# A change to a kernel

A Trainium2 kernel in raw Bass. Each change is traced through the code before it is run; then its result is given, and at the end why.

## The inputs

From the reference program:

~~~python
D_MODEL = 1024
BATCH = 1
SEQ = 256
DEPTH = 1
GRID_W = 64
CTX_LEN = 256
RET_HEADS = 8
RET_QK_DIM = 128
RET_V_DIM = 256
RET_QK = RET_HEADS * RET_QK_DIM
RET_V = RET_HEADS * RET_V_DIM
RET_CHUNK = 128
ROPE_BASE = 10000.0
CONV_DIM = D_MODEL
CONV_WIDTH = 31
N_BRANCHES = 2
N_GROUPS = 4
EXPERTS_PER_GROUP = 8
N_EXPERTS = N_GROUPS * EXPERTS_PER_GROUP
EXPERT_TOP_K = 2
EXPERT_FF = 512
LN_EPS = 1e-5
ALPHA = (2.0 * DEPTH) ** 0.25
BETA = (8.0 * DEPTH) ** -0.25
Q_OFF = 0
K_OFF = Q_OFF + RET_QK
V_OFF = K_OFF + RET_QK
G_OFF = V_OFF + RET_V
GLU_OFF = G_OFF + RET_V
GATE_OFF = GLU_OFF + 2 * CONV_DIM
IN_COLS = GATE_OFF + N_BRANCHES * D_MODEL
DEPTH_2 = 2
N_MIXERS = 2
RMS_EPS = 1e-6
GMLP_EXPAND = 2
GMLP_WIDTH = GMLP_EXPAND * D_MODEL
GMLP_CHUNK = 128
GMLP_GROUPS = 8
GMLP_GROUP_WIDTH = GMLP_WIDTH // GMLP_GROUPS
HEAD_DIM = 64
HEADS_PER_GROUP = D_MODEL // HEAD_DIM
DILATED_GROUPS = ((128, 1), (512, 4), (2048, 16))
N_DIL_GROUPS = len(DILATED_GROUPS)
def setup_inputs(seed=0):
    out = dict(first_inputs(seed))
    for name, value in second_inputs(seed + 1).items():
        if name != "x":
            out[name + "_2"] = value
    return out
def setup_inputs(seed=0):
    import zlib
    import numpy as np
    out = dict(_drawn_inputs(seed))
    spreads = {}
    factors = {'b_ada': 5.249,
     'b_in': 8.0,
     'conv_dw_b': 8.0,
     'conv_ln_g': 26.051,
     'conv_ln_b': 49.476,
     'b_conv_out': 32.61,
     'b_mix_out': 21.913,
     'b_router_grp': 22.998,
     'b_router_exp': 28.041,
     'a_ln_b_2': 5.443,
     'ret_decay_fwd': 3.601,
     'ret_decay_bwd': 3.572,
     'ln1_b': 2.957,
     'ln2_b': 3.235}
    for name, (base, spread) in spreads.items():
        noise = np.random.default_rng([zlib.crc32(name.encode()), seed]).standard_normal(out[name].shape)
        drawn = base * np.exp(spread * noise) if base else spread * noise
        out[name] = __import__('jax').numpy.asarray(drawn.astype(out[name].dtype))
    for name, factor in factors.items():
        out[name] = (out[name] * factor).astype(out[name].dtype)
    return out
~~~

## The kernel

This version passes the check below. Parts that the changes do not touch are left out, as marked.

~~~python
from contextlib import ExitStack
import numpy as np
import concourse.bass as bass
from concourse import mybir
F32 = mybir.dt.float32
F32R = mybir.dt.float32r
ALU = mybir.AluOpType
ACT = mybir.ActivationFunctionType
AX_X = mybir.AxisListType.X
P = 128
T = 256
NT = T // P
D = 1024
KC = D // P
W = 512
HALF_K = 512
UC = HALF_K // P
H = 8
DK = 128
DV = 256
# ... lines 21 to 28 left out
HD = 64
DIL = 3
LN_EPS = 1e-5
RMS_EPS = 1e-6
ALPHA = 2.0 ** 0.25
RING = 6
ARENA = 53200 - RING * UC * W
FLAG_AT = 16512
RING_AT = FLAG_AT + 32
ARENA_AT = RING_AT + 4 * RING * UC * W
# ... lines 39 to 44 stand in the diff
VCOLS = [4, 5, 6, 7]
QCOLS = [0, 1]
GCOLS = [8, 9, 10, 11]
GATECOLS = [16, 17, 18, 19]
BCOLS = list(range(12)) + [12, 13, 14, 15, 18, 19, 16, 17]
BKIND = (["q", "q", "k", "k", "v", "v"] * 2) + ["q", "q", "k", "k", "z", "z", "v", "v"]
BGROUP = [0] * 6 + [1] * 6 + [2] * 8
BIDX = [0, 1] * 10
def attention_slots():
    after = {t: [] for t in range(20)}
# ... lines 55 to 64 stand in the diff
        def S(name):
            if name not in sems:
                sems[name] = ctx.enter_context(nc.semaphore(name))
            return sems[name]
        arena = nc.alloc_sbuf_tensor_at("arena", [P, ARENA], F32, offset=ARENA_AT)
        at = [0]
        def carve(*shape, on=None):
            n = int(np.prod(shape))
            o = at[0] if on is None else on
            if on is None:
                at[0] += n
                assert at[0] <= ARENA, at[0]
            v = arena[:, o:o + n]
            if len(shape) == 2:
                v = v.rearrange("p (a b) -> p a b", a=shape[0])
            if len(shape) == 3:
                v = v.rearrange("p (a b c) -> p a b c", a=shape[0], b=shape[1])
            if len(shape) == 4:
                v = v.rearrange("p (a b c d) -> p a b c d", a=shape[0], b=shape[1], c=shape[2])
            return v, o
        def single_pass(name, *shape, on=None):
            return nc.alloc_sbuf_tensor_at(name, [P] + list(shape), F32R, offset=RING_AT if on is None else ARENA_AT + 4 * on)
        ring = nc.alloc_sbuf_tensor_at("ring", [P, RING, UC, W], F32, offset=RING_AT)
        aux, _ = carve(AUXN, W)
        x, _ = carve(NT, D)
        XT, o_XT = carve(16, T)
        XT2, o_XT2 = carve(8, T)
# ... lines 92 to 100 left out
        consts, o_cn = carve(3 * NT * T + 2 * T + 2 * NT * P + 4 * NT * HD + DIL * 2 * P + P)
        small, o_sm = carve(836)
        conv, _ = carve(KC, T, on=o_ml)
        cz, _ = carve(NT, D, on=o_zp)
        mod_ctx, _ = carve(2048, on=o_S)
        z_tok, _ = carve(2, NT, W, on=o_S + 2048)
        roped, _ = carve(2, NT, W, on=o_XT2)
        o_lo, _ = carve(NT, 4 * DV, on=o_kc)
        o_hi, _ = carve(NT, 4 * DV, on=o_XT2)
        sg, _ = carve(NT, H * DV, on=o_vc)
        gates, _ = carve(NT, 2048, on=o_v)
        mod_tail, _ = carve(4096, on=o_S)
        u_lat, _ = carve(NT, D, on=o_v)
        u_ctx, _ = carve(NT, D, on=o_v + 2048)
        x_ctx, _ = carve(NT, D, on=o_vc)
        s_lat, _ = carve(KC, P, on=o_qT)
        s_ctx, _ = carve(KC, P, on=o_kT)
# ... lines 118 to 151 left out
        ps = ctx.enter_context(nc.psum_tensor("ps", [P, 8, W], F32))
        def pair(p):
            return ps[:, 2 * p:2 * p + 2, :]
        units = []
        first = {}
# ... lines 157 to 169 left out
        n_before = len(units)
        first["moe"] = n_before
        n_moe = 6 * NE
        units += [None] * n_moe
        stream("a", a["a_w_in_2"][0], [4, 5, 6, 7, 0, 1, 2, 3, 8, 9, 10, 11], 2)
# ... lines 175 to 180 stand in the diff
            w = a["w_exp_gate"] if kind == "gate" else a["w_exp_up"]
            return w[0, bass.ds(e, 1), HALF_K * j:HALF_K * (j + 1), :].rearrange("e (k p) c -> p (e k) c", p=P)
        def end_of(name, t, nk=2):
            return first[name] + (t + 1) * nk
# ... lines 185 to 187 left out
        def bring(key, vec, unit):
            row_of[key] = len(rows)
            rows.append(vec)
            row_after.setdefault(unit, []).append(len(rows) - 1)
        def vec(name, c, i=0):
            return a[name][i:i + 1, W * c:W * (c + 1)]
# ... lines 194 to 278 left out
        take("moe_y0", 2)
        take("moe_y1", 3)
        for c in range(2):
            bring(("ln2_g", c), vec("ln2_g", c), first["a"])
            bring(("ln2_b", c), vec("ln2_b", c), first["a"])
        for c in range(2):
            bring(("pre0", c), vec("norm_pre_2", c, 0), first["a"] + 5)
        for c in range(2):
            take_side(("aT", c))
        for t in range(8):
            take_main(("a", t))
        for c in range(4):
            bring(("a_ln_g", c), vec("a_ln_g_2", c), first["a"] + (8 if c < 2 else 14))
            bring(("a_ln_b", c), vec("a_ln_b_2", c), first["a"] + (8 if c < 2 else 14))
# ... lines 293 to 334 left out
        def freed(ins, key):
            ins.then_inc(S("pair_free%d" % plan[key][0]), 1)
        def buf(key):
            return pair(plan[key][0])
        def heads_T(t, tt):
            return slice(4 * t, 4 * t + 4), slice(P * tt, P * (tt + 1))
        free0 = o_XT2 + 2048
        b_qT, _ = carve(2, KC, T, on=o_XT)
        b_kT, _ = carve(2, KC, T, on=free0)
        b_v, _ = carve(NT, D, on=free0 + 4096)
# ... lines 345 to 354 stand in the diff
        b_q, _ = carve(NT, HEADS, on=o_sm + 288)
        a_v, _ = carve(NT, 2048, on=free0)
        a_u, _ = carve(NT, 2048, on=free0 + 4096)
        a_z, _ = carve(NT, 2048, on=free0 + 8192)
        a_ws, _ = carve(KC, P, on=free0 + 12288)
        a_wsT, _ = carve(KC, P, on=free0 + 13312)
# ... lines 361 to 367 stand in the diff
        he, _ = carve(FF, on=free0 + 1536)
        heT_hi = single_pass("heT_hi", FF // P, SLOTS, on=free0 + 2048)
        heT_lo = single_pass("heT_lo", FF // P, SLOTS, on=free0 + 11264)
        ye_hi = single_pass("ye_hi", D, on=free0 + 2560)
        ye_lo = single_pass("ye_lo", D, on=free0 + 5008)
        slot_weight, _ = carve(2, on=free0 + 14740)
        weighted, _ = carve(T, on=free0 + 14744)
        w_hi = single_pass("w_hi", HI, UC, W, on=free0 + 15000)
        w_lo = single_pass("w_lo", RING, UC, W)
        assert free0 + 15000 + HI * UC * W <= o_S
        sel, _ = carve(NT, SLOTS, on=free0 + 3584)
        selw, _ = carve(NT, SLOTS, on=free0 + 3840)
        selT = single_pass("selT", T, on=free0 + 4096)
        iota, _ = carve(T, on=free0 + 4352)
        before, _ = carve(P, on=free0 + 4608)
        ones, _ = carve(P, on=free0 + 4736)
        hits, _ = carve(NT, NE, on=free0 + 4864)
        slot_of, _ = carve(NT, NE, on=free0 + 4928)
        most, _ = carve(2, on=free0 + 4992)
        flag_f = arena[0:1, free0 + 5000:free0 + 5001]
        comb, _ = carve(NT, NE, on=free0 + 6144)
        rt, o_rt = carve(1024, on=free0 + 6300)
        h_tok, _ = carve(NT, D, on=free0 + 8192)
        assert free0 + 8192 + 2048 <= o_v + 4096
        norm_eps = [LN_EPS] * H + [LN_EPS, LN_EPS, LN_EPS, RMS_EPS, LN_EPS, RMS_EPS, RMS_EPS, RMS_EPS]
        OFF = {"": 0, "_b": NE}
        MOE_NORM = H + 2
        block = ctx.enter_context(nc.Block())
        @block.sync
        def _(sp):
# ... lines 398 to 404 left out
            sp.dma_start(lg[:, 0:H], a["ret_decay_fwd"].broadcast_to([P, H])).then_inc(S("load_df"), 16)
            sp.dma_start(lg[:, H:2 * H], a["ret_decay_bwd"].broadcast_to([P, H])).then_inc(S("load_db"), 16)
# ... lines 407 to 414 stand in the diff
                        sp.wait_ge(S("row_used"), r - AUXN + 1)
                    sp.dma_start(aux[:, r % AUXN, :], rows[r].broadcast_to([P, W])).then_inc(S("row_full%d" % (r % AUXN)), 16)
            for n in range(n_before):
                unit(n, units[n])
                rows_for(n)
                if n == n_before - 1:
                    sp.wait_ge(S("unit_done"), end_of("conv", 1))
# ... lines 422 to 433 left out
            def expert_units(r, e0, base, shift):
                for j, kind in enumerate(("gate", "gate", "up", "up", "down", "down")):
                    n = base + j
                    if shift is None:
                        wait = n - RING + 1
                    else:
                        wait = shift * 6 + (n - RING + 1)
                    sp.wait_ge(S("unit_done" + r), wait)
                    sp.dma_start(ring[:, n % RING], moe_src(kind, e0, j % 2)).then_inc(S("w_full%d%s" % (n % RING, r)), 16)
# ... lines 443 to 446 left out
            with sp.If(more > 0):
                sp.wait_ge(S("unit_done"), n_before + n_moe)
                for j, kind in enumerate(("gate", "gate", "up", "up", "down", "down")):
                    sp.dma_start(ring[:, j], moe_src(kind, 0, j % 2)).then_inc(S("w_full%d_b" % j), 16)
# ... lines 451 to 453 left out
            for n in range(n_before + n_moe, len(units)):
                if n == first["a"]:
                    sp.wait_ge(S("unit_done"), n)
# ... lines 457 to 465 left out
        def _(pe):
            def claim(key):
                p, k = plan[key]
                if k > 1:
                    pe.wait_ge(S("pair_free%d" % p), k - 1)
                return pair(p)
            def weights(n):
                pe.wait_ge(S("w_full%d" % (n % RING)), 16 * (n // RING + 1))
                return ring[:, n % RING]
            def gemm(name, t, key, lhs, nk=2, moving=NT):
                o = claim(key)
                for j in range(nk):
                    n = first[name] + nk * t + j
                    w = weights(n)
                    for tt in range(moving):
# ... lines 481 to 486 stand in the diff
            def xt2(k, tt):
                return XT2[:, k, P * tt:P * (tt + 1)]
            def turn(key, src, sem, value=1):
                o = claim(key)
                for tt in range(NT):
                    for j in range(4):
                        mm = pe.transpose(o[:, tt, P * j:P * (j + 1)], src(tt, j), ident)
                mm.then_inc(S(sem), 1)
# ... lines 495 to 501 left out
            for k in range(KC):
                mm = pe.transpose(o[:, 1, 32 * k:32 * (k + 1)], rows32[:, P * k:P * (k + 1)], ident[0:32, 0:32])
            mm.then_inc(S("rows_turned"), 1)
# ... lines 505 to 507 left out
            for s in range(2):
                pe.wait_ge(S("u_ready"), s + 1)
                src = (u_lat, u_ctx)[s]
# ... lines 511 to 523 left out
            def gemm_both(name, t):
                for s in range(2):
                    o = claim("%s_%s%d" % (name, ("lat", "ctx")[s], t))
                    for j in range(2):
                        n = first[name] + 2 * t + j
                        w = weights(n)
                        for tt in range(NT):
                            for c in range(UC):
                                mm = pe.matmul(o[:, tt, :], XT[:, 8 * s + UC * j + c, P * tt:P * (tt + 1)], w[:, c, :],
                                               start=(j == 0 and c == 0), stop=(j == 1 and c == UC - 1))
                        if s == 1:
                            mm.then_inc(S("unit_done"), 1)
                    if s == 0:
                        mm.then_inc(S("lat_done"), 1)
            def turn_roped(sem, t, key):
# ... lines 539 to 552 left out
            for i in range(4):
                o = claim(("S", i))
                for h in (2 * i, 2 * i + 1):
                    pe.wait_ge(S("k_decayed"), h + 1)
                    kd = tmp[:, h % 2, :].rearrange("p (t d n) -> p t d n", t=NT, d=2)
                    for d in range(2):
                        for tt in range(NT):
                            mm = pe.matmul(o[:, h % 2, DV * d:DV * (d + 1)], kd[:, tt, d, :],
# ... lines 561 to 565 left out
            def ret_scores(i):
                o = claim(("sc", i))
                for h in (2 * i, 2 * i + 1):
                    for mt in range(NT):
                        mm = pe.matmul(o[:, h % 2, T * mt:T * (mt + 1)], kT[:, h, P * mt:P * (mt + 1)], qT[:, h, :],
                                       start=True, stop=True)
                mm.then_inc(S("ret_scored"), 1)
            def ret_values(i):
                o = claim(("av", i))
                for h in (2 * i, 2 * i + 1):
                    pe.wait_ge(S("ret_masked"), h + 1)
                    A = tmp[:, h % 2, :].rearrange("p (m n) -> p m n", m=NT)
                    Q = tmp[:, 4 + h % 2, :].rearrange("p (d n) -> p d n", d=2)
                    for nt in range(NT):
# ... lines 580 to 582 left out
                        for d in range(2):
                            mm = pe.matmul(o[:, h % 2, DV * nt:DV * (nt + 1)], Q[:, d, P * nt:P * (nt + 1)],
# ... lines 585 to 632 left out
            for tt in range(NT):
                for k in range(KC):
                    mm = pe.matmul(o[:, tt, 0:36], xt2(k, tt), wr[:, k, :], start=(k == 0), stop=(k == KC - 1))
# ... lines 636 to 645 left out
            def wide_product(bank, lhs_hi, lhs_lo, n, base, e, r, begin, end):
# ... lines 647 to 655 left out
                for c in range(UC):
                    mm = pe.matmul(ps[:, bank, :], lhs_hi(c), w_lo[:, (base + n) % RING, c, :], start=False, stop=(end and c == UC - 1))
# ... lines 658 to 660 left out
            def gather(half, e, r):
                for k in range(4):
                    for tt in range(NT):
                        mm = pe.matmul(ps[:, (2, 0)[half], P * k:P * (k + 1)],
# ... lines 665 to 667 left out
            def turn_selection(r):
                for tt in range(NT):
                    mm = pe.transpose(ps[:, 3, P * tt:P * (tt + 1)], selw[:, tt, :], ident)
                mm.then_inc(S("sel_turned"), 1)
            def scatter(begin, r):
                for tt in range(NT):
                    for j in range(2):
                        pe.matmul(y[tt][:, j, :], selT[:, P * tt:P * (tt + 1)], ye_hi[:, W * j:W * (j + 1)],
                                  start=begin, stop=False, skip_group_check=True)
                        mm = pe.matmul(y[tt][:, j, :], selT[:, P * tt:P * (tt + 1)], ye_lo[:, W * j:W * (j + 1)],
                                       start=False, stop=False, skip_group_check=True)
                mm.then_inc(S("scattered"), 1)
            def expert(e, base, r, head, tail, begin):
# ... lines 681 to 697 left out
                for j in range(FF // P):
                    mm = pe.transpose(ps[:, 3, P * j:P * (j + 1)], he[:, P * j:P * (j + 1)], ident)
                mm.then_inc(S("h_turned"), 1)
# ... lines 701 to 733 left out
            pe.wait_ge(S("a_in_ready"), 1)
            for c in range(2):
                turn(("aT", c), lambda tt, j: h_tok[:, tt, W * c + P * j:W * c + P * (j + 1)], "aT_turned")
# ... lines 737 to 743 stand in the diff
                o = claim(("wsT", c))
                for j in range(4):
                    mm = pe.transpose(o[:, 0, P * j:P * (j + 1)], a_ws[:, 4 * c + j, :], ident)
                if c == 1:
                    mm = pe.transpose(o[:, 1, 0:KC], a_bsr, ident[0:KC, 0:KC])
                mm.then_inc(S("wsT_turned"), 1)
            pe.wait_ge(S("wsT_ready"), 2)
            pe.wait_ge(S("v_normed"), 1)
            for i in range(4):
                o = claim(("sv", i))
                for tt in range(NT):
                    for g in (2 * i, 2 * i + 1):
                        mm = pe.matmul(o[:, tt, 256 * (g % 2):256 * (g % 2 + 1)], a_wsT[:, g, :],
# ... lines 757 to 770 stand in the diff
            for c in range(2):
# ... lines 772 to 778 stand in the diff
                    turn(("bqk", t - 1), lambda tt, j: b_rope[:, (n_rope - 1) % 2, tt, P * j:P * (j + 1)], "b_turned")
                for act, g, c in slots[t]:
                    if act == "scores":
                        if c == 0:
                            for key in [("bqk", tq) for tq in range(20) if BKIND[tq] in "qk" and BGROUP[tq] == g]:
                                pair_evacuated(pe, key)
                        for i in range(2):
                            o = claim((act, g, c, i))
                            for hh in range(2):
                                h = 4 * c + 2 * i + hh
                                r = slice(HD * (h % 2), HD * (h % 2) + HD)
                                for tt in range(NT):
                                    n = P * (tt + 1)
                                    mm = pe.matmul(o[:, hh, P * tt:P * tt + n], b_qT[r, g % 2, h // 2, P * tt:P * (tt + 1)],
                                                   b_kT[r, g % 2, h // 2, 0:n], start=True, stop=True)
                            mm.then_inc(S("b_scored"), 1)
                    elif act == "turn":
                        pe.wait_ge(S("b_probs"), 4 * (4 * g + c) + 4)
                        for i in range(2):
                            o = claim((act, g, c, i))
                            for hh in range(2):
                                for s in range(3):
                                    mm = pe.transpose(o[:, hh, P * s:P * (s + 1)], b_p[:, 2 * i + hh, P * s:P * (s + 1)], ident)
                            mm.then_inc(S("b_p_turned"), 1)
                    else:
                        for i in range(2):
                            pair_evacuated(pe, ("turn", g, c, i))
                        if c == 0:
                            for tv in range(20):
                                if BKIND[tv] == "v" and BGROUP[tv] == g:
                                    pair_evacuated(pe, ("b", tv))
# ... lines 810 to 816 stand in the diff
                            mm = pe.matmul(o[:, 1, HD * hh:HD * (hh + 1)], pT[:, 2 * P:3 * P], b_v[:, 1, cols], start=False, stop=True)
                        mm.then_inc(S("b_valued"), 1)
            pe.wait_ge(S("b_o_ready"), 1)
            for c in range(2):
                turn(("oT", c), lambda tt, j: b_z[:, tt, W * c + P * j:W * c + P * (j + 1)], "oT_turned")
# ... lines 822 to 828 stand in the diff
            def link(ins):
                chain[0] += 1
# ... lines 831 to 833 left out
            def row_done(key=None):
                if key is None:
# ... lines 836 to 839 left out
            def free_pair(key):
                dve.sem_inc(S("pair_free%d" % plan[key][0]), 1)
# ... lines 842 to 845 left out
            def row_stats(src, width):
# ... lines 847 to 851 left out
                for tt in range(NT):
                    ins = dve.bn_aggr(mv[:, tt, :], stats[:, tt, 0:n, :])
                    if tt == 1:
                        norms[0] += 1
                        ins.then_inc(S("stats_ready"), 1)
# ... lines 857 to 883 left out
                dve.tensor_tensor(mv[:, :, 1], sq, mv[:, :, 1], ALU.add).then_inc(S("stats_ready"), 1)
# ... lines 885 to 933 left out
            for t in range(4):
# ... lines 935 to 937 left out
                for m, dst in enumerate((mod_lat, mod_ctx)):
                    if t < 2:
                        ins = dve.tensor_tensor(dst[:, W * t:W * (t + 1)], p_[:, m, :], row, ALU.add)
                    else:
                        ins = dve.scalar_tensor_tensor(dst[:, W * t:W * (t + 1)], p_[:, m, :], 1.0, row, ALU.add, ALU.add)
# ... lines 943 to 987 left out
            def rope_four(t, ready):
# ... lines 989 to 999 left out
                for tt in range(NT):
                    ins = dve.tensor_tensor(roped[:, t, tt, :], roped[:, t, tt, :], tmp[:, 2 + tt, :], ALU.add)
# ... lines 1002 to 1053 left out
            def mask_scores(i):
                dve.wait_ge(S("ret_scored"), i + 1)
                for h in (2 * i, 2 * i + 1):
# ... lines 1057 to 1059 left out
                    Q = tmp[:, 4 + h % 2, :].rearrange("p (d n) -> p d n", d=2)
# ... lines 1061 to 1065 left out
            def head_norm(i):
                o = buf(("av", i))
                for h in (2 * i, 2 * i + 1):
# ... lines 1069 to 1081 left out
                    dst = (o_lo, o_hi)[h // 4]
# ... lines 1083 to 1120 left out
            for t in range(8):
                row = row_ready(dve, ("ada_tail", t))
                dve.wait_ge(S("unit_done"), end_of("ada_tail", t))
                src = buf(("ada_tail", t))[:, 0, :]
                dst = mod_tail[:, W * t:W * (t + 1)]
# ... lines 1126 to 1135 left out
            for t in range(2):
# ... lines 1137 to 1144 left out
                ins = dve.tensor_tensor(v, v, gates[:, :, W * t:W * (t + 1)], ALU.add)
# ... lines 1146 to 1269 left out
            def output_left(e, j, base, r):
                dve.wait_ge(S("ye_hi"), (e + OFF[r]) * 2 + (j + 1))
                half = slice(W * j, W * (j + 1))
                dve.scalar_tensor_tensor(ye_lo[:, half], ps[:, 1 + j, :], slot_weight[:, 0:1], ye_hi[:, half].bitcast(F32),
                                         ALU.mult, ALU.subtract).then_inc(S("ye_lo"), 1)
            def expert(e, base, r, rd, tail):
# ... lines 1276 to 1279 left out
                dve.wait_ge(S("unit_done" + r), e * 6 + (base + 3))
                dve.tensor_scalar(selT[:, :], ps[:, 3, 0:T], 0.0, None, ALU.is_gt).then_inc(S("selT"), 1)
                dve.wait_ge(S("silu"), (e + OFF[r]) + 1)
                dve.wait_ge(S("unit_done" + r), e * 6 + (base + 4))
# ... lines 1284 to 1287 left out
                dve.tensor_tensor(heT_lo[:, :, :], four_chunks(3), heT_hi[:, :, :].bitcast(F32), ALU.subtract).then_inc(S("hT_lo"), 1)
# ... lines 1289 to 1313 left out
            for tt in range(NT):
                g2 = gt[:, 3 * D:4 * D].rearrange("p (a b) -> p a b", a=2)
                hv = h_tok[:, tt, :].rearrange("p (a b) -> p a b", a=2)
                freed(dve.tensor_tensor(hv, buf("moe_y%d" % tt), g2, ALU.mult), "moe_y%d" % tt)
# ... lines 1318 to 1321 left out
            row_stats(lambda tt: x[:, tt, :], D)
            apply_norm(lambda tt: x[:, tt, :], lambda tt: x[:, tt, :])
            for c in range(2):
# ... lines 1325 to 1330 stand in the diff
            apply_norm(lambda tt: a_v[:, tt, :], lambda tt: a_v[:, tt, :])
            for c in range(4):
# ... lines 1333 to 1335 left out
            for c in range(2):
                dve.wait_ge(S("wsT_turned"), c + 1)
                o = buf(("wsT", c))
                ins = dve.tensor_tensor(a_wsT[:, 4 * c:4 * c + 4, :], o[:, 0, :].rearrange("p (g t) -> p g t", g=4),
# ... lines 1340 to 1346 left out
            for i in range(4):
                pair_evacuated(dve, ("a", 4 + i))
                dve.wait_ge(S("sv_done"), i + 1)
                o = buf(("sv", i))
# ... lines 1351 to 1354 left out
                free_pair(("sv", i))
            for t in range(4):
# ... lines 1357 to 1362 stand in the diff
            link(dve.tensor_tensor(x, x, y2, ALU.add))
# ... lines 1364 to 1369 stand in the diff
            for t in range(20):
                if BKIND[t] in "qk":
                    tab = 0 if BKIND[t] == "q" else 1
                    dve.wait_ge(S("unit_done"), end_of("b", t))
                    raw = buf(("b", t))
# ... lines 1375 to 1378 left out
                    dst = b_rope[:, n_rope % 2]
# ... lines 1380 to 1390 left out
                    dve.tensor_tensor(dst, dst, b_t2, ALU.add).then_inc(S("b_roped"), 1)
                    n_rope += 1
                for act, g, c in slots[t]:
# ... lines 1394 to 1415 left out
                    elif act == "values":
                        dve.wait_ge(S("b_valued"), 4 * g + c + 1)
# ... lines 1418 to 1425 left out
            for g in range(DIL):
                ins = dve.tensor_tensor(b_e[:, g], b_q, b_nm[:, g], ALU.subtract)
# ... lines 1428 to 1439 left out
            for c in range(4):
                pair_evacuated(dve, ("values", 2, c))
# ... lines 1442 to 1447 left out
            one(dve.tensor_tensor(acc[0], acc[0], acc[1], ALU.add))
            one(dve.tensor_tensor(acc[0], acc[0], acc[2], ALU.add))
# ... lines 1450 to 1455 stand in the diff
            dve.tensor_tensor(x, x, y2, ALU.add).then_inc(S("out_ready"), 1)
        @block.gpsimd
        def _(pool):
            pool.memset(minus_half, -0.5).then_inc(S("half_set"), 1)
            pool.wait_ge(S("half_set"), 1)
            def norm_powers(first_norm, last_norm):
                for n in range(first_norm, last_norm):
                    pool.wait_ge(S("stats_ready"), n + 1)
                    pool.tensor_scalar(ms, mv[:, :, 1], norm_eps[n], None, ALU.add).then_inc(S("eps_added"), 1)
                    pool.wait_ge(S("eps_added"), n + 1)
                    pool.tensor_tensor(rstd, ms, minus_half, ALU.pow).then_inc(S("rstd_ready"), 1)
            def remainders(base, r):
                with pool.Fori(0, NE) as e:
                    for j, n in enumerate(POOL_UNITS):
                        pool.wait_ge(S("hi_ready"), (e + OFF[r]) * 6 + (n + 1))
                        pool.tensor_tensor(w_lo[:, (base + n) % RING], ring[:, (base + n) % RING], w_hi[:, n % HI].bitcast(F32), ALU.subtract).then_inc(S("pool_lo"), 1)
            norm_powers(0, MOE_NORM)
            remainders(n_before, "")
            pool.wait_ge(S("flag_set"), 1)
# ... lines 1475 to 1481 stand in the diff
                src = buf(key) if view is None else view(buf(key))
                freed(act.activation(dst, src, func), key)
            def chunks(dstT, c, o=0):
                return dstT[:, o + 4 * c:o + 4 * c + 4, :].rearrange("p k (t n) -> p t k n", t=NT)
            def four(p_):
                return p_.rearrange("p t (k n) -> p t k n", k=4)
            act.wait_ge(S("rows_turned"), 1)
            act.activation(sT, buf("turn_rows")[:, 0, 0:16], ACT.Silu).then_inc(S("silu_c"), 1)
            act.activation(cwT, buf("turn_rows")[:, 1, 0:256].rearrange("p (k n) -> p k n", k=KC), ACT.Copy).then_inc(S("pair_free2"), 1)
# ... lines 1491 to 1518 left out
            def decays(h):
                if h >= 2:
                    act.wait_ge(S("ret_summed"), h - 1)
                Q = tmp[:, 4 + h % 2, :].rearrange("p (d n) -> p d n", d=2)
# ... lines 1523 to 1562 left out
            def leading(n, e, base, r, start=False):
                m = base + n
                if not start:
                    act.wait_ge(S("unit_done" + r), e * 6 + (m - HI + 1))
                act.wait_ge(S("w_full%d%s" % (m % RING, r)), e * 16 + 16 * (m // RING + 1))
                act.activation(w_hi[:, n % HI], ring[:, m % RING], ACT.Copy).then_inc(S("hi_ready"), 1)
            def gathered(e, r):
                act.wait_ge(S("gathered0"), (e + OFF[r]) + 1)
                act.activation(xe_hi[:, 0:4, :], ps[:, 2, :].rearrange("p (k s) -> p k s", k=4), ACT.Copy).then_inc(S("xe_hi0"), 1)
            def output(e, j, base, r):
                act.wait_ge(S("unit_done" + r), e * 6 + (base + 5 + j))
                act.activation(ye_hi[:, W * j:W * (j + 1)], ps[:, 1 + j, :], ACT.Copy, scale=slot_weight[:, 0:1]).then_inc(S("ye_hi"), 1)
            def expert(e, base, r, head, tail):
                leading(3, e, base, r)
                act.wait_ge(S("unit_done" + r), e * 6 + (base + 2))
# ... lines 1578 to 1581 left out
                act.activation(weighted, ps[:, 3, 0:T], ACT.Copy, accum_out=slot_weight[:, 0:1]).then_inc(S("slot_weight"), 1)
# ... lines 1583 to 1587 left out
                act.activation(heT_hi[:, :, :], ps[:, 3, :].rearrange("p (k s) -> p k s", k=4), ACT.Copy).then_inc(S("hT"), 1)
# ... lines 1589 to 1603 left out
                expert(NE - 1, base, r, False, True)
            experts(n_before, "")
            act.wait_ge(S("flag_set"), 1)
# ... lines 1607 to 1633 stand in the diff
                        if g:
                            act.wait_ge(S("b_valued"), 4 * (g - 1) + 2 * BIDX[t] + 2)
                        dst = b_v[:, :, W * BIDX[t]:W * (BIDX[t] + 1)]
                        freed(act.activation(dst, buf(("b", t)), ACT.Copy), ("b", t))
                    else:
                        freed(act.activation(b_z[:, :, W * BIDX[t]:W * (BIDX[t] + 1)], buf(("b", t)), ACT.Silu), ("b", t))
                if t and BKIND[t - 1] in "qk":
                    n_rope += 1
                    act.wait_ge(S("b_turned"), n_rope)
                    dst = (b_qT, b_kT)[BKIND[t - 1] == "k"][:, BGROUP[t - 1] % 2]
                    evacuate(("bqk", t - 1), chunks(dst, BIDX[t - 1]), four)
                for what, g, c in slots[t]:
                    if what == "turn":
# ... lines 1647 to 1655 stand in the diff
                            act.wait_ge(S("b_maxed"), 4 * (4 * g + c) + hh + 1)
                            for tt in range(NT):
                                r = slice(P * tt, P * tt + P * (tt + 1))
                                ins = act.activation(b_p[:, hh, r], b_p[:, hh, r], ACT.Exp, bias=b_nm[:, g, tt, h:h + 1],
# ... lines 1660 to 1671 stand in the diff
    f = np.float32
    tok = np.arange(T)
    m = (np.arange(P)[:, None] + P * np.arange(NT)[None, :])[:, :, None]
# ... lines 1675 to 1721 left out
~~~

## The check

Each version is built for the chip and then run in the instruction-level simulator with its race detector on. The run must end, and the outputs must be finite and agree with the reference within bounds. A version can fail by a data race, a semaphore race, a deadlock, NaN or inf, wrong values, a read of memory that it has not written, or a refusal by the build. The simulator fills memory that was never written with NaN and refuses most reads of bytes that still belong to an earlier tile.

## Change 1, to the kernel above

~~~diff
--- before.py
+++ after.py
@@ -39,6 +39,7 @@
 HI = 3
 POOL_UNITS = (2, 4)
 DVE_UNITS = (0, 1, 3, 5)
+RING2 = 4
 AUXN = 4
 GLU = [12, 14, 13, 15]
 KCOLS = [2, 3]
@@ -55,10 +56,12 @@
     for g, first in ((0, 5), (1, 11), (2, 16)):
         for c in range(4):
             for stage, name in enumerate(("scores", "turn", "values")):
-                t = first + c + stage
-                late = t > 19 or (g == 2 and name == "values")
-                after[19 if late else t].append(((3 + stage, c) if late else (2 - stage, c), name, g, c))
-    return {t: [s[1:] for s in sorted(steps)] for t, steps in after.items()}
+                if first + c + stage < 19:
+                    after[first + c + stage].append(((2 - stage, c), name, g, c))
+    steps = {t: [s[1:] for s in sorted(a)] for t, a in after.items()}
+    steps[18] = [s for s in steps[18] if s[0] != "values"]
+    steps[19] = [("values", 2, 0), ("turn", 2, 2), ("scores", 2, 3), ("values", 2, 1), ("turn", 2, 3), ("values", 2, 2), ("values", 2, 3)]
+    return steps
 def build(nc, a, out):
     with ExitStack() as ctx:
         sems = {}
@@ -175,6 +178,10 @@
         stream("a_out", a["a_w_out_2"][0], range(2), 4)
         stream("b", a["b_w_in_2"][0], BCOLS, 2)
         stream("b_out", a["b_w_out_2"][0], range(2), 2)
+        slots_of, fills = [], []
+        for n in range(len(units)):
+            slots_of.append(n % RING if n < first["a"] else (n - first["a"]) % RING2)
+            fills.append(slots_of.count(slots_of[n]))
         def moe_src(kind, e, j):
             if kind == "down":
                 return a["w_exp_down"][0, bass.ds(e, 1), :, W * j:W * (j + 1)].rearrange("e (k p) c -> p (e k) c", p=P)
@@ -345,10 +352,9 @@
         b_acc, _ = carve(DIL, NT, HEADS, HD, on=free0 + 6144)
         b_z, _ = carve(NT, D, on=free0 + 12288)
         b_p, _ = carve(4, 384, on=free0 + 14336)
-        b_pT, _ = carve(4, 4, 384, on=free0 + 15872)
-        b_t2, _ = carve(NT, W, on=free0 + 22016)
-        b_rope, _ = carve(2, NT, W, on=free0 + 23040)
-        assert free0 + 25088 <= o_cn
+        b_pT, _ = carve(2, 4, 384, on=free0 + 15872)
+        b_t2, _ = carve(NT, W, on=free0 + 18944)
+        b_rope, _ = carve(2, NT, W, on=free0 + 19968)
         b_nm, _ = carve(DIL, NT, HEADS, on=o_sm)
         b_s, _ = carve(DIL, NT, HEADS, on=o_sm + 96)
         b_e, _ = carve(DIL, NT, HEADS, on=o_sm + 192)
@@ -361,7 +367,16 @@
         a_tri, _ = carve(P, on=free0 + 14336)
         a_bs, _ = carve(KC, on=free0 + 14336 + P)
         a_bsr = arena[0:KC, free0 + 14600:free0 + 14600 + P]
-        y2, _ = carve(NT, D, on=free0 + 21744)
+        y2, _ = carve(NT, D, on=free0 + 6144)
+        xt2_hi = single_pass("xt2_hi", KC, T, on=o_XT2)
+        xt2_lo = single_pass("xt2_lo", KC, T, on=free0 + 22016)
+        yt_hi = single_pass("yt_hi", 16, T, on=o_XT)
+        yt_lo = single_pass("yt_lo", 16, T, on=free0)
+        ot_hi = single_pass("ot_hi", KC, T, on=o_XT)
+        ot_lo = single_pass("ot_lo", KC, T, on=o_XT + KC * T)
+        w_hi2 = [single_pass("w_hi2_%d" % i, UC, W, on=(RING2 + i - RING) * UC * W) for i in range(2)]
+        w_hi2.append(single_pass("w_hi2_2", UC, W, on=free0 + 24064))
+        w_lo2 = single_pass("w_lo2", RING2, UC, W)
         xe_hi = single_pass("xe_hi", KC, SLOTS, on=free0)
         xe_lo = single_pass("xe_lo", KC, SLOTS, on=free0 + 10240)
         sge, _ = carve(FF, on=free0 + 1024)
@@ -407,8 +422,9 @@
             sp.dma_start(pos, a["c_pos"]).then_inc(S("load_pos"), 16)
             def unit(n, src):
                 if n >= RING:
-                    sp.wait_ge(S("unit_done"), n - RING + 1)
-                sp.dma_start(ring[:, n % RING], src.rearrange("(k p) c -> p k c", p=P)).then_inc(S("w_full%d" % (n % RING)), 16)
+                    sp.wait_ge(S("unit_done"), n - RING + 1 if n < first["a"] else max(first["a"], n - RING2 + 1))
+                k = slots_of[n]
+                sp.dma_start(ring[:, k], src.rearrange("(k p) c -> p k c", p=P)).then_inc(S("w_full%d" % k), 16)
             def rows_for(n):
                 for r in row_after.get(n, []):
                     if r >= AUXN:
@@ -481,6 +497,24 @@
                         for c in range(UC):
                             mm = pe.matmul(o[:, tt, :], lhs(UC * j + c, tt), w[:, c, :],
                                            start=(j == 0 and c == 0), stop=(j == nk - 1 and c == UC - 1))
+                    mm.then_inc(S("unit_done"), 1)
+            def gemm_parts(name, t, key, hi, lo, nk=2):
+                o = claim(key)
+                for j in range(nk):
+                    m = first[name] + nk * t + j - first["a"]
+                    w = w_hi2[m % HI]
+                    pe.wait_ge(S("w_hi_full"), m + 1)
+                    for tt in range(NT):
+                        for c in range(UC):
+                            x_ = slice(P * tt, P * (tt + 1))
+                            pe.matmul(o[:, tt, :], hi[:, UC * j + c, x_], w[:, c, :], start=(j == 0 and c == 0), stop=False)
+                            pe.matmul(o[:, tt, :], lo[:, UC * j + c, x_], w[:, c, :], start=False, stop=False)
+                    pe.wait_ge(S("w_lo_full"), m + 1)
+                    for tt in range(NT):
+                        for c in range(UC):
+                            x_ = slice(P * tt, P * (tt + 1))
+                            mm = pe.matmul(o[:, tt, :], hi[:, UC * j + c, x_], w_lo2[:, m % RING2, c, :],
+                                           start=False, stop=(j == nk - 1 and c == UC - 1))
                     mm.then_inc(S("unit_done"), 1)
             def xt(k, tt):
                 return XT[:, k, P * tt:P * (tt + 1)]
@@ -737,7 +771,7 @@
             for c in range(2):
                 pair_evacuated(pe, ("aT", c))
             for t in range(8):
-                gemm("a", t, ("a", t), xt2)
+                gemm_parts("a", t, ("a", t), xt2_hi, xt2_lo)
             pe.wait_ge(S("load_ws"), 16)
             pe.wait_ge(S("load_bs"), 16)
             for c in range(2):
@@ -757,14 +791,14 @@
                                        a_v[:, tt, 256 * g:256 * (g + 1)], start=True, stop=True)
                 mm.then_inc(S("sv_done"), 1)
             for t in range(8, 12):
-                gemm("a", t, ("a", t), xt2)
+                gemm_parts("a", t, ("a", t), xt2_hi, xt2_lo)
             for c in range(4):
                 pe.wait_ge(S("y_gated"), c + 1)
                 turn(("yT", c), lambda tt, j: a_z[:, tt, W * c + P * j:W * c + P * (j + 1)], "yT_turned")
             for c in range(4):
                 pair_evacuated(pe, ("yT", c))
             for t in range(2):
-                gemm("a_out", t, ("a_out", t), xt, nk=4)
+                gemm_parts("a_out", t, ("a_out", t), yt_hi, yt_lo, nk=4)
             pe.wait_ge(S("b_in_ready"), 1)
             for c in range(2):
                 turn(("bT", c), lambda tt, j: y2[:, tt, W * c + P * j:W * c + P * (j + 1)], "bT_turned")
@@ -772,7 +806,7 @@
                 pair_evacuated(pe, ("bT", c))
             n_rope = 0
             for t in range(20):
-                gemm("b", t, ("b", t), xt2)
+                gemm_parts("b", t, ("b", t), xt2_hi, xt2_lo)
                 if t and BKIND[t - 1] in "qk":
                     n_rope += 1
                     pe.wait_ge(S("b_roped"), n_rope)
@@ -810,7 +844,7 @@
                         o = claim((act, g, c))
                         for hh in range(4):
                             h = 4 * c + hh
-                            pT = b_pT[:, c, hh, :]
+                            pT = b_pT[:, c % 2, hh, :]
                             cols = slice(HD * h, HD * (h + 1))
                             pe.matmul(o[:, 0, HD * hh:HD * (hh + 1)], pT[:, 0:P], b_v[:, 0, cols], start=True, stop=True)
                             pe.matmul(o[:, 1, HD * hh:HD * (hh + 1)], pT[:, P:2 * P], b_v[:, 0, cols], start=True, stop=False)
@@ -822,7 +856,7 @@
             for c in range(2):
                 pair_evacuated(pe, ("oT", c))
             for t in range(2):
-                gemm("b_out", t, ("b_out", t), xt)
+                gemm_parts("b_out", t, ("b_out", t), ot_hi, ot_lo)
         @block.vector
         def _(dve):
             chain = [0]
@@ -1325,6 +1359,14 @@
                 gain_bias(x, "ln2_g", "ln2_b", c)
             rms(x, h_tok, None, "pre0")
             dve.sem_inc(S("a_in_ready"), 1)
+            def rest_part(name, c, hi, lo):
+                dve.wait_ge(S(name + "_hi"), c + 1)
+                def part(v):
+                    return v[:, 4 * c:4 * c + 4, :].rearrange("p k (t n) -> p t k n", t=NT)
+                src = buf((name, c)).rearrange("p t (k n) -> p t k n", k=4)
+                freed(dve.tensor_tensor(part(lo), src, part(hi).bitcast(F32), ALU.subtract), (name, c))
+            for c in range(2):
+                rest_part("aT", c, xt2_hi, xt2_lo)
             for t in range(4):
                 pair_evacuated(dve, ("a", t))
             row_stats(lambda tt: a_v[:, tt, :], 2048)
@@ -1357,6 +1399,8 @@
                 pair_evacuated(dve, ("a", 8 + t))
                 v = a_z[:, :, W * t:W * (t + 1)]
                 dve.tensor_tensor(v, v, a_u[:, :, W * t:W * (t + 1)], ALU.mult).then_inc(S("y_gated"), 1)
+            for c in range(4):
+                rest_part("yT", c, yt_hi, yt_lo)
             for t in range(2):
                 pair_evacuated(dve, ("a_out", t))
             rms(y2, y2, None, "post0")
@@ -1364,6 +1408,8 @@
             settle()
             rms(x, y2, None, "pre1")
             dve.sem_inc(S("b_in_ready"), 1)
+            for c in range(2):
+                rest_part("bT", c, xt2_hi, xt2_lo)
             dve.wait_ge(S("load_c_rope2"), 16)
             dve.wait_ge(S("load_c_mask"), 16)
             n_rope = 0
@@ -1450,6 +1496,8 @@
             for t in (16, 17):
                 pair_evacuated(dve, ("b", t))
             dve.tensor_tensor(b_z, b_z, acc[0], ALU.mult).then_inc(S("b_o_ready"), 1)
+            for c in range(2):
+                rest_part("oT", c, ot_hi, ot_lo)
             for t in range(2):
                 pair_evacuated(dve, ("b_out", t))
             rms(y2, y2, None, "post1")
@@ -1475,7 +1523,17 @@
             more = pool.value_load(flag[0:1, 0:1], min_val=0, max_val=1)
             with pool.If(more > 0):
                 remainders(0, "_b")
-            norm_powers(MOE_NORM, len(norm_eps))
+            def remainders_to(end):
+                for n in range(first["a"] + left[0], end):
+                    m = n - first["a"]
+                    pool.wait_ge(S("w_hi_full"), m + 1)
+                    pool.tensor_tensor(w_lo2[:, m % RING2], ring[:, m % RING2], w_hi2[m % HI][:, :, :].bitcast(F32), ALU.subtract).then_inc(S("w_lo_full"), 1)
+                left[0] = end - first["a"]
+            left = [0]
+            for n, end in ((0, first["a"] + 1), (1, first["a"] + 11), (2, first["b"] + 1),
+                           (3, first["b"] + 2), (4, len(units)), (5, len(units))):
+                norm_powers(MOE_NORM + n, MOE_NORM + n + 1)
+                remainders_to(end)
         @block.scalar
         def _(act):
             def evacuate(key, dst, view=None, func=ACT.Copy):
@@ -1607,27 +1665,44 @@
             more = act.value_load(flag[0:1, 0:1], min_val=0, max_val=1)
             with act.If(more > 0):
                 experts(0, "_b")
-            for c in range(2):
-                act.wait_ge(S("aT_turned"), c + 1)
-                evacuate(("aT", c), chunks(XT2, c), four)
+            led = [first["a"]]
+            def leading_to(done):
+                while led[0] < min(done + HI, len(units)):
+                    n = led[0]
+                    m = n - first["a"]
+                    if m >= HI:
+                        act.wait_ge(S("unit_done"), n - HI + 1)
+                    elif m == HI - 1:
+                        act.wait_ge(S("stats_ready"), MOE_NORM + 1)
+                    act.wait_ge(S("w_full%d" % slots_of[n]), 16 * fills[n])
+                    act.activation(w_hi2[m % HI][:, :, :], ring[:, slots_of[n]], ACT.Copy).then_inc(S("w_hi_full"), 1)
+                    led[0] += 1
+            def lead_part(name, c, dst):
+                act.wait_ge(S(name + "_turned"), c + 1)
+                act.activation(chunks(dst, c), four(buf((name, c))), ACT.Copy).then_inc(S(name + "_hi"), 1)
+            leading_to(first["a"])
+            for c in range(2):
+                lead_part("aT", c, xt2_hi)
             for t in range(12):
+                leading_to(end_of("a", t) - 1)
                 act.wait_ge(S("unit_done"), end_of("a", t))
                 dst = (a_v, a_u, a_z)[t // 4][:, :, W * (t % 4):W * (t % 4 + 1)]
                 freed(act.activation(dst, buf(("a", t)), ACT.Gelu if t < 8 else ACT.Silu), ("a", t))
             for c in range(4):
-                act.wait_ge(S("yT_turned"), c + 1)
-                evacuate(("yT", c), chunks(XT, c), four)
+                lead_part("yT", c, yt_hi)
             def evac_y(key, ready):
                 freed(act.activation(y2[:, :, W * key[1]:W * (key[1] + 1)], buf(key), ACT.Copy), key)
             for t in range(2):
+                leading_to(end_of("a_out", t, 4) - 1)
                 act.wait_ge(S("unit_done"), end_of("a_out", t, 4))
                 evac_y(("a_out", t), None)
-            for c in range(2):
-                act.wait_ge(S("bT_turned"), c + 1)
-                evacuate(("bT", c), chunks(XT2, c), four)
+            leading_to(first["b"])
+            for c in range(2):
+                lead_part("bT", c, xt2_hi)
             n_rope = 0
             for t in range(20):
                 g = BGROUP[t]
+                leading_to(end_of("b", t) - 1)
                 if BKIND[t] in "vz":
                     act.wait_ge(S("unit_done"), end_of("b", t))
                     if BKIND[t] == "v":
@@ -1647,9 +1722,9 @@
                         n = 4 * g + c
                         for i in range(2):
                             act.wait_ge(S("b_p_turned"), 2 * n + i + 1)
-                            if g:
-                                act.wait_ge(S("b_valued"), 4 * (g - 1) + c + 1)
-                            freed(act.activation(b_pT[:, c, 2 * i:2 * i + 2, :], buf(("turn", g, c, i))[:, :, 0:384], ACT.Copy), ("turn", g, c, i))
+                            if n >= 2:
+                                act.wait_ge(S("b_valued"), n - 1)
+                            freed(act.activation(b_pT[:, c % 2, 2 * i:2 * i + 2, :], buf(("turn", g, c, i))[:, :, 0:384], ACT.Copy), ("turn", g, c, i))
                     elif what == "scores":
                         for hh in range(4):
                             h = 4 * c + hh
@@ -1660,12 +1735,13 @@
                                                      accum_out=b_s[:, g, tt, h:h + 1])
                                 if tt == 1:
                                     ins.then_inc(S("b_probs"), 1)
+            leading_to(first["b_out"])
             act.wait_ge(S("b_ediff"), 1)
             act.activation(b_e, b_e, ACT.Exp).then_inc(S("b_eexp"), 1)
             for c in range(2):
-                act.wait_ge(S("oT_turned"), c + 1)
-                evacuate(("oT", c), chunks(XT, c), four)
+                lead_part("oT", c, ot_hi)
             for t in range(2):
+                leading_to(end_of("b_out", t) - 1)
                 act.wait_ge(S("unit_done"), end_of("b_out", t))
                 evac_y(("b_out", t), None)
 def tables():
~~~

### Trace

1. Hunks in order.
- `RING2 = 4` added.
- `attention_slots`: tail rebuilt by hand for t=18 and t=19.
- `slots_of`, `fills`: ring slot and fill count per unit.
- `b_pT` goes from 4 to 2 buffers; `b_t2` and `b_rope` move; an assert goes.
- `y2` moves to free0+6144; new `xt2_*`, `yt_*`, `ot_*`, `w_hi2`, `w_lo2`.
- SP `unit`: new wait on `unit_done`, new slot.
- PE: `gemm_parts` (waits `w_hi_full`, `w_lo_full`) replaces `gemm` for a, a_out, b and b_out; `b_pT` index is `c % 2`.
- DVE: `rest_part` after aT, yT, bT and oT, which frees the pair.
- Pool: `remainders_to` interleaved with the norms.
- ACT: `leading_to`, `lead_part`; the turn wait becomes `n >= 2`, `b_valued` n-1.

2. Schedule. For t<19 a trip holds values n, turn n+1, scores n+2. At t=18 only turn (2,1) and scores (2,2) remain; t=19 has the seven listed steps, so all 36 appear. Does a values step wait for a v tile not yet computed? Group 2 v tiles are t=18 and 19, so values (2,0) at t=18 would have waited for tile 19; it now stands in t=19, after that gemm.

3. `b_pT` with two buffers. Turn n writes buffer n%2, last read by values n-2, and waits `b_valued` ≥ n-1, which is that step's completion. n=2: waits 1. n=8 at t=17: waits 7, given by (1,2). n=10 at t=19: waits 9, and values (2,0) precedes turn (2,2) on PE. n=11 waits 10, and values (2,1) precedes turn (2,3). No cycle.

4. Memory in words. `b_pT` 3072: 15872..18944; `b_t2` to 19968; `b_rope` to 22016; `xt2_lo` to 24064; `w_hi2_2` 24064..26112. With aux 2048, x 2048, XT 4096 and XT2 2048 carved first, o_XT2=8192 and free0=10240. ARENA=53200-12288=40912; consts takes 3968 and small 836, so o_cn ≤ 36108. The old assert gave o_cn ≥ 35328. `w_hi2_2` ends at 36352, so it covers between 244 and 1024 words at the start of consts. By the size expression the first 1536 words are `3*NT*T`. The lines that place views in consts are left out, so whether live tables lie there cannot be shown. This stays a possible fault only.

5. `w_hi2[0]` and `[1]` have `on` = -4096 and -2048, which are ring slots 4 and 5, unused by units with RING2=4. `w_lo2` lies on ring slots 0..3, so the remainder overwrites its raw weights in place, after `w_hi_full` shows ACT has read them. Elementwise with identical patterns, this holds. `fills` counts all fills of a slot up to and including unit n's, MoE placeholders included, so `16 * fills[n]` matches the increments.

6. Reuse of activations. `yt_lo` covers `a_v`, last read by the sv matmuls; DVE has waited for `sv_done` 4. `y2` covers half of `a_u`; ACT writes it after a_out's `unit_done`, behind the `y_gated` reads. `ot_*` cover `b_qT`, read by scores long before `oT_turned`. Both PSUM readers of a turned pair are ordered by `name_hi`, and the pair is freed only by DVE. These close.

7. Operands: Pool reads and writes only SBUF in `remainders_to`; DVE has one PSUM input in `rest_part`. Legal.

8. Pool order. Norm 0, unit 0, norm 1, units 1..10, norm 2. Norm 2 needs `a_v`, units 0..7, already covered. ACT leads three units; tile t leads through a+2t+3, whose wait is `unit_done` a+2t+1. PE can reach that. No cycle here by itself.

9. SP's new wait, with A = `first["a"]`:
`sp.wait_ge(S("unit_done"), ... max(first["a"], n - RING2 + 1))`.
n=A..A+3: waits A. n=A+4: waits A+1. n=A+5: waits A+2. The old wait, n-RING+1, gave A for n=A+5, so all six first loads could be issued before PE did any unit of a. Which DMAs on SP's program stand behind these waits? The rows: `for r in row_after.get(n, [])`, and in the first loop `rows_for(n)` follows `unit(n, units[n])`.

10. Which row is needed before unit A? `bring(("pre0", c), vec("norm_pre_2", c, 0), first["a"] + 5)` attaches both pre0 rows to unit A+5, and this line is unchanged. DVE runs `rms(x, h_tok, None, "pre0")` and only then `dve.sem_inc(S("a_in_ready"), 1)`. PE does `pe.wait_ge(S("a_in_ready"), 1)`, turns aT, waits for `pair_evacuated(pe, ("aT", c))`, and only then starts `gemm_parts("a", 0, ...)`, the first increment of `unit_done` past A.

11. Does the chain close on itself? SP at unit A+4 needs `unit_done` A+1. That needs PE's unit A, which needs aT, which needs `a_in_ready`, which needs the pre0 rows, which SP issues only at n=A+5. Even if the omitted loop body called `rows_for(n)` before `unit(n)`, the rows of A+5 would still stand behind unit A+4 and its wait for A+1. So the order of those two calls does not matter.

12. Might another wait release it? `unit_done` values above A come only from `gemm_parts` at this point, and PE is blocked before it. ACT has led A, A+1 and A+2; Pool has done unit A's remainder and waits at most for later stats or for `w_hi_full`. Neither increments `unit_done`. The four ln2 rows sit at A and arrive, so DVE gets through ln2 and stops at pre0. The body of `rms` and lines 457 to 465 of SP are left out; only rms taking no row, or a separate early issue of pre0, would break the cycle, and the printed key and `bring` speak against both.

13. Weighing. The cycle SP (unit A+4) → PE (unit A) → DVE (pre0 row) → SP (rows of A+5) holds on every schedule and is met at the very start of the second layer's first product, before any b-stage change. The overlap of `w_hi2_2` with consts is only a possible fault, and its damage would show later. The forecast is a hang: the four-slot ring no longer lets SP run ahead to the unit that carries the pre0 rows.

Verdict before the run: it deadlocks (chance of passing: 5 in 100).

### Result

The version deadlocked.

~~~text
DeadlockException: Deadlock detected!
simulate(): machine quiescent with 20 timeline(s) still parked — deadlock:
  core 0 I-2984: parked on SemWait { wait: SyncWait { sync_type: semaphore, id: 201, ant_name: Some("a_in_ready"), wait_mode: sem_ge_imm, wait_value: Some(1), wait_reg: None }, receive_overhead_ns: 12 }
  core 0 I-468: parked on SemWait { wait: SyncWait { sync_type: semaphore, id: 131, ant_name: Some("unit_done"), wait_mode: sem_ge_imm, wait_value: Some(273), wait_reg: None }, receive_overhead_ns: 0 }
  core 0 I-7069: parked on SemWait { wait: SyncWait { sync_type: semaphore, id: 109, ant_name: Some("row_full0"), wait_mode: sem_ge_imm, wait_value: Some(208), wait_reg: None }, receive_overhead_ns: 7 }
  core 0 I-7879: parked on SemWait { wait: SyncWait { sync_type: semaphore, id: 203, ant_name: Some("w_hi_full"), wait_mode: sem_ge_imm, wait_value: Some(4), wait_reg: None }, receive_overhead_ns: 35 }
[cut]
~~~

## Trying a fix

Steps 9 to 11 found it: `a_in_ready` 1 is PE's wait, `unit_done` 273 SP's at unit A+4 (so A is 272), `row_full0` 208 likely DVE's for a pre0 row. Those rows must ride on a unit no later than A+3; the `a_ln` rows can stay.

~~~diff
--- before.py
+++ after.py
@@ -290,5 +290,5 @@
             bring(("ln2_b", c), vec("ln2_b", c), first["a"])
         for c in range(2):
-            bring(("pre0", c), vec("norm_pre_2", c, 0), first["a"] + 5)
+            bring(("pre0", c), vec("norm_pre_2", c, 0), first["a"] + RING2 - 1)
         for c in range(2):
             take_side(("aT", c))
~~~

Unit A+3 waits only for `unit_done` A, so the pre0 rows go out before any wait on a product of the second layer; row order stays ln2, pre0, a_ln. Two risks remain: the left-out `bring` lines may hang a pre1 row on unit 4 or 5 of b, repeating the cycle there, and `w_hi2_2` reaches into the start of consts. Neither can be excluded from printed lines. Chance of passing: 66 in 100.

The patched version passed the check.

The run confirms that moving the pre0 rows cured the cycle and that the `a_ln` rows could stay; it was a simulator run, not one on a chip. No wait is added, and the four-slot ring keeps its throttle. The try's guess at left-out `bring` lines, a pre1 row on unit 4 or 5 of b, did not show as a hang. Its doubt about `w_hi2_2` raised no fault, and the views in consts remain unprinted.

## Why change 1 failed

The deciding rule is from the code: a wait cannot be met when the increment that it needs lies behind something which the same queue issues only after that wait. The Trainium skill's page on debugging hangs lists unsatisfiable semaphore waits as a cause of hangs, so a chip would hang too (not run). Before the change `n - RING + 1` protected these rows: their unit waited only for a count already reached.

The trace in hindsight. The forecast was right, and steps 9 to 11 decided it. One detail is false: step 2's pattern for t<19 (values n, turn n+1, scores n+2) fails, for example, at t=16, which holds values 7, no turn and scores 8; the forecast did not rest on it. Step 12 rested on the left-out body of `rms` and on left-out lines of SP; the wait on a row in the message supports it. Step 4's doubt about `w_hi2_2` over consts stands unchanged in the patched version, which passed, so the check found no fault there; the views in consts are not printed.

To carry over. When a load ring gets shallower, recompute each load's wait, and check that nothing which the same queue issues after that wait, at that unit or a later one, such as rows, is needed for the increment that the wait expects.
